# A change to a kernel

A Trainium2 kernel in Tile. Each change is traced through the code before it is run; then its result is given, and at the end why.

## The inputs

From the reference program:

~~~python
D_MODEL = 1024
BATCH = 1
SEQ = 256
DEPTH = 2
N_A = DEPTH // 2
N_B = DEPTH - N_A
N_HEADS = 8
HEAD_DIM = D_MODEL // (2 * N_HEADS)
V_DIM = 2 * HEAD_DIM
CONV_WIDTH = 3
N_GROUPS = 4
EXPERTS_PER_GROUP = 4
N_EXPERTS = N_GROUPS * EXPERTS_PER_GROUP
TOP_K = 2
D_EXPERT = D_MODEL // 2
Q_BLOCK = 128
EPS = 1e-6
NEG_INF = -1e30
kernel_name = "yoco_shortconv_diffattn_hmoe_adaln"
_drawn_inputs = setup_inputs
def setup_inputs(seed: int = 0) -> dict:
    key = jax.random.key(seed)
    ks = iter(jax.random.split(key, 40))
    D = D_MODEL
    f32 = jnp.float32
    def nrm(shape, s):
        return jax.random.normal(next(ks), shape, f32) * s
    return {
        "x": nrm((BATCH, SEQ, D), 1.0),
        "c": nrm((BATCH, D), 1.0),
        "mod_w": nrm((DEPTH, D, 6 * D), 0.5 * D ** -0.5),
        "mod_b": nrm((DEPTH, 6 * D), 0.02),
        "norm_mix_g": 1.0 + nrm((DEPTH, D), 0.02),
        "norm_ffn_g": 1.0 + nrm((DEPTH, D), 0.02),
        "conv_in_w": nrm((N_A, D, 3 * D), D ** -0.5),
        "conv_w": nrm((N_A, CONV_WIDTH, D), CONV_WIDTH ** -0.5),
        "conv_b": nrm((N_A, D), 0.02),
        "conv_out_w": nrm((N_A, D, D), D ** -0.5),
        "kv_mod_w": nrm((D, 2 * D), 0.5 * D ** -0.5),
        "kv_mod_b": nrm((2 * D,), 0.02),
        "kv_norm_g": 1.0 + nrm((D,), 0.02),
        "kv_w": nrm((D, 2 * D), D ** -0.5),
        "q_w": nrm((N_B, D, D), D ** -0.5),
        "lam_q1": nrm((N_B, HEAD_DIM), 0.1),
        "lam_k1": nrm((N_B, HEAD_DIM), 0.1),
        "lam_q2": nrm((N_B, HEAD_DIM), 0.1),
        "lam_k2": nrm((N_B, HEAD_DIM), 0.1),
        "subln_g": 1.0 + nrm((N_B, V_DIM), 0.02),
        "o_w": nrm((N_B, D, D), D ** -0.5),
        "router_group_w": nrm((DEPTH, D, N_GROUPS), D ** -0.5),
        "router_group_b": nrm((DEPTH, N_GROUPS), 0.01),
        "router_exp_w": nrm((DEPTH, D, N_EXPERTS), D ** -0.5),
        "router_exp_b": nrm((DEPTH, N_EXPERTS), 0.01),
        "exp_w1": nrm((DEPTH, N_EXPERTS, D, D_EXPERT), D ** -0.5),
        "exp_w3": nrm((DEPTH, N_EXPERTS, D, D_EXPERT), D ** -0.5),
        "exp_w2": nrm((DEPTH, N_EXPERTS, D_EXPERT, D), D_EXPERT ** -0.5),
        "final_norm_g": 1.0 + nrm((D,), 0.02),
    }
def setup_inputs(seed=0):
    import zlib
    import numpy as np
    out = dict(_drawn_inputs(seed))
    spreads = {}
    factors = {'norm_mix_g': 3.212,
     'norm_ffn_g': 3.769,
     'conv_b': 6.073,
     'kv_mod_b': 5.704,
     'kv_norm_g': 8.0,
     'lam_q1': 4.506,
     'lam_k1': 5.762,
     'lam_q2': 4.751,
     'lam_k2': 8.0,
     'subln_g': 7.807,
     'router_group_b': 6.49,
     'router_exp_b': 7.587,
     'final_norm_g': 2.743}
    for name, (base, spread) in spreads.items():
        noise = np.random.default_rng([zlib.crc32(name.encode()), seed]).standard_normal(out[name].shape)
        drawn = base * np.exp(spread * noise) if base else spread * noise
        out[name] = __import__('jax').numpy.asarray(drawn.astype(out[name].dtype))
    for name, factor in factors.items():
        out[name] = (out[name] * factor).astype(out[name].dtype)
    return out
~~~

## The kernel

This version passes the check below. Parts that the changes do not touch are left out, as marked.

~~~python
import math
from contextlib import ExitStack
import concourse.bass as bass
import concourse.tile as tile
from concourse import mybir
from concourse._compat import with_exitstack
from concourse.masks import make_identity
F32 = mybir.dt.float32
FR = mybir.dt.float32r
BF16 = mybir.dt.bfloat16
I32 = mybir.dt.int32
ALU = mybir.AluOpType
AF = mybir.ActivationFunctionType
AX = mybir.AxisListType
PSUM = bass.MemoryType.PSUM
D = 1024
S = 256
K = 8
NH = 8
NE = 16
CAP = 64
EPS = 1e-6
LAMBDA_INIT = 0.8 - 0.6 * math.exp(-0.3)
NW = 15
NT = 10
LA = 3
OV = 3, 6
@with_exitstack
def tile_yoco_trunk(ctx: ExitStack, tc: tile.TileContext,
# ... lines 30 to 34 left out
    PE, V, A, G = nc.tensor, nc.vector, nc.scalar, nc.gpsimd
    const = ctx.enter_context(tc.tile_pool(name="const", bufs=1))
    wp = ctx.enter_context(tc.tile_pool(name="wp", bufs=NW))
    bigp = ctx.enter_context(tc.tile_pool(name="bigp", bufs=4))
    rowp = ctx.enter_context(tc.tile_pool(name="rowp", bufs=2))
    p2k = ctx.enter_context(tc.tile_pool(name="p2k", bufs=NT))
    p1 = ctx.enter_context(tc.tile_pool(name="p1", bufs=1))
    sm = ctx.enter_context(tc.tile_pool(name="sm", bufs=1))
    acc = ctx.enter_context(tc.tile_pool(name="acc", bufs=7, space=PSUM))
    gvp = ctx.enter_context(tc.tile_pool(name="gvp", bufs=1, space=PSUM))
    ctx.enter_context(tc.manual_schedule())
    def ps(name):
        return acc.tile([128, 512], F32, name=name, tag="acc")
    def hi_part(hi, a):
        A.activation(hi, a, AF.Copy)
    def lo_part(eng, lo, a, hi):
        eng.tensor_tensor(lo, a, hi.bitcast(F32), op=ALU.subtract)
    def t2k(name, dt=F32, n=512):
        return p2k.tile([128, n], dt, name=name, tag="t2k")
    def pk(w):
        return w.rearrange("(p k) f -> p k f", p=128)
    def kp(w):
        return w.rearrange("(k p) f -> p k f", p=128)
    def half(h):
        return slice(512 * h, 512 * h + 512)
    stream = []
    def add(*ks, n=2):
        for i in range(n):
            for key, src in ks:
                m = src.shape[1] // n
                stream.append((key, i * m, src[:, i * m:i * m + m]))
    def vecs(key, n=8):
        src, i = vec_src[key], vec_at.setdefault(key, 0)
        for k in range(i, i + n):
            stream.append((("vec",) + key, k, pk(src)[:, k:k + 1]))
        vec_at[key] = i + n
    vec_src = {("mod", l, i): mod_w[l][:, 2048 * i:2048 * i + 2048] for l in range(2) for i in range(3)}
    vec_src["kvm", 0, 0] = kv_mod_w
    vec_at = {}
    def pair(l, n, last=False):
        es = (2 * n, 2 * n + 1)
        add(*((("w1", l, e), pk(exp_w1[l, e])) for e in es))
        add(*((("w3", l, e), pk(exp_w3[l, e])) for e in es), n=4 if last else 2)
        if last:
            for h in range(2):
                add(*((("w2", l, e, h), pk(exp_w2[l, e])[:, :, half(h)]) for e in es), n=2 + 2 * h)
        else:
            add(*((("w2", l, e), pk(exp_w2[l, e])) for e in es))
    CIN = [(blk, j) for j in range(2) for blk in "cvb"]
    GA = [("mod", 0, 1)] * 8 + [("mod", 0, 2)] * 8 + [("kvm", 0, 0)] * 8
    GAN = (1, 1), (1, 1), (1, 2), (2, 1), (1, 2), (2, 1), (1, 0), (1, 0)
    GB = [("mod", 1, 0)] * 8 + [("mod", 1, 1)] * 8 + [("mod", 1, 2)] * 8
    def halves(key, src, gs, n=(1, 1)):
        for i in range(2):
            stream.append((key, 4 * i, src[:, 4 * i:4 * i + 4]))
            for _ in range(n[i]):
                vecs(gs.pop(0), 1)
# ... lines 92 to 102 left out
    KVG = (2, 2), (2, 2), (1, 1), (1, 1)
# ... lines 104 to 110 left out
        for _ in range((4, 0)[i]):
# ... lines 112 to 114 left out
    where, size, tiles = {}, {}, {}
# ... lines 116 to 121 left out
    def upto(n):
        while nxt[0] < min(n, len(stream)):
            key, k0, src = stream[nxt[0]]
            kn, fn = src.shape[1:]
            if kn * fn < 2048:
                if part[1] == 2048:
                    part[:] = [wp.tile([128, 2048], F32, name="w"), 0]
                w = part[0][:, part[1]:part[1] + kn * fn].rearrange("p (n f) -> p n f", n=kn)
                part[1] += kn * fn
            else:
                w = wp.tile([128, kn, fn], F32, name="w")
# ... lines 133 to 138 left out
    front, last_read, spare = [0], [None], [0]
    def ahead():
        if last_read[0] is not None:
            left[last_read[0]] -= 1
            last_read[0] = None
        while front[0] < len(left) and left[front[0]] == 0:
            front[0] += 1
        upto(front[0] + NW - spare[0])
    def W(key, k):
        k0 = k - k % size[key]
        ahead()
        i = last_read[0] = where[key, k0]
        upto(i + 1)
        return tiles[key, k0][:, k - k0, :]
    prepared, order = {}, []
    def prepare(n):
        while len(prepared) < min(n, len(order)):
            kk = order[len(prepared)]
            w = W(*kk)
            hi, lo = t2k("whi", FR), t2k("wlo", FR)
            if kk[0][0] == "o" and kk[1] % 2 and kk[1] < 6:
                G.tensor_copy(hi, w)
            else:
                hi_part(hi, w)
            lo_part(V, lo, w, hi)
            prepared[kk] = hi, lo
    def parts(key, k):
        prepare(order.index((key, k)) + LA)
        return prepared[key, k]
    class Proj:
        def __init__(self, key, xh, xl, across, name):
            self.key, self.xh, self.xl, self.across = key, xh, xl, across
            self.p = [ps(name), ps(name)]
            if across:
                for p in self.p:
                    PE.matmul(p, lhsT=zero.to_broadcast([128, 128]), rhs=zero.to_broadcast([128, 512]),
                              start=True, stop=False)
        def step(self, k, tts=(0, 1)):
            wh, wl = parts(self.key, k)
            xh, xl = self.xh(k), self.xl(k)
            for i, (w, x) in enumerate(((wh, xh), (wh, xl), (wl, xh))):
                first, last = k + i == 0, k + i == K + 1
                if self.across:
                    for b in range(4):
                        PE.matmul(self.p[b // 2][:, 256 * (b % 2):256 * (b % 2) + 256],
                                  lhsT=w[:, 128 * b:128 * b + 128], rhs=x,
                                  start=False, stop=last and b % 2 == 1)
                else:
                    for tt in tts:
                        PE.matmul(self.p[tt], lhsT=x[:, 128 * tt:128 * tt + 128], rhs=w,
                                  start=first, stop=last)
    xs = const.tile([128, 2, D], F32, name="xs")
    R = const.tile([43, 512], F32, name="R")
    def to_R(r, src, pat):
        a = src.rearrange(pat, f=512)
        A.dma_start(R[r:r + a.shape[0], :], a)
    to_R(40, c, "o (r f) -> (o r) f")
    to_R(0, mod_b, "l (r f) -> (l r) f")
    for tt in range(2):
        nc.sync.dma_start(xs[:, tt], x[0, 128 * tt:128 * tt + 128, :])
    to_R(28, norm_mix_g, "l (r f) -> (l r) f")
    upto(3)
# ... lines 201 to 204 left out
    to_R(38, final_norm_g, "(r f) -> r f")
    ident = const.tile([128, 128], F32, name="ident")
    make_identity(nc, ident)
    neghalf = const.tile([128, 16], F32, name="neghalf")
    G.memset(neghalf, -0.5)
    zero = const.tile([128, 1], BF16, name="zero")
    G.memset(zero, 0.0)
    ones = const.tile([128, 128], F32, name="ones")
    G.memset(ones, 1.0)
    iot = const.tile([128, 128], F32, name="iot")
    G.iota(iot, pattern=[[1, 128]], base=0, channel_multiplier=0,
           allow_small_or_imprecise_dtypes=True)
    tri = const.tile([128, 128], F32, name="tri")
    G.iota(tri, pattern=[[-1, 128]], base=0, channel_multiplier=1,
           allow_small_or_imprecise_dtypes=True)
    G.tensor_scalar(tri, tri, 0.0, 1.0, op0=ALU.is_lt, op1=ALU.mult)
    low4 = const.tile([128, 4, 4], F32, name="low4")
    G.iota(low4, pattern=[[1, 4], [-1, 4]], base=0, channel_multiplier=0,
           allow_small_or_imprecise_dtypes=True)
    G.tensor_scalar(low4, low4, 0.0, 1.0, op0=ALU.is_gt, op1=ALU.mult)
    tmp = rowp.tile([128, D], F32, name="row")
    C33 = tmp[0:33, 0:128]
# ... lines 227 to 229 left out
    rb = const.tile([128, 2, 20], F32, name="rb")
# ... lines 231 to 244 left out
    Rc = const.tile([128, K, 21], F32, name="Rc")
    V.tensor_copy(Rc, pcol[:, 0:21 * K].rearrange("p (k v) -> p k v", k=K))
    cact = const.tile([128, K], F32, name="cact")
    A.activation(cact, Rc[:, :, 20], AF.Silu)
    class Vecs:
        def __init__(self, key, r):
            self.key, self.r, self.k, self.cols = ("vec",) + key, r, 0, {}
        def step(self):
            k = self.k
            if k == 0:
                self.p = gvp.tile([128, 512], F32, name="pg")
                for j in range(4):
                    PE.matmul(self.p[32 * j:32 * j + 32], lhsT=ident[0:42, self.r + j:self.r + j + 1].to_broadcast([42, 32]),
                              rhs=R[0:42], start=True, stop=False)
            w = W(self.key, k)
            for j in range(4):
                PE.matmul(self.p[32 * j:32 * j + 32], lhsT=cact[:, k:k + 1].to_broadcast([128, 32]),
                          rhs=w[:, half(j)], start=False, stop=k == K - 1)
            self.k += 1
            if self.k == K:
                self.rows = p1.tile([128, 512], F32, name="vrow")
                A.activation(self.rows, self.p, AF.Copy)
                for v in self.want:
                    self.column(v)
        def column(self, v):
            c = self.cols[v] = sm.tile([128, K], F32, name="pcs", bufs=4)
            for h in range(2):
                G.dma_start(c[64 * h:64 * h + 64], self.rows[32 * (2 * v + h):32 * (2 * v + h) + 1])
        def columns(self):
            p = ps("pcl")
            for k in range(K):
                for h in range(2):
                    PE.matmul(p[64 * h:64 * h + 64, 2 * k:2 * k + 2], lhsT=self.rows[:, k::8],
                              rhs=ident[:, 32 * h:32 * h + 65:64], start=True, stop=True)
            for v in range(2):
                self.cols[v] = p[:, v:2 * K:2]
        def row(self, v):
            row = rowp.tile([128, D], F32, name="row")
            for h in range(2):
                p = ps("pr")
                j = 32 * (2 * v + h)
                PE.matmul(p, lhsT=ident[:, j:j + 1].to_broadcast([128, 128]), rhs=self.rows, start=True, stop=True)
                A.activation(row[:, half(h)], p, AF.Copy)
            return row
    def mod_vecs(l, i, want):
        v = Vecs(("mod", l, i), 12 * l + 4 * i)
        v.want = want
        return v
    def shift_scale(prefix, sh, sc, gidx):
        gsc = const.tile([128, K], F32, name=prefix + "gs")
        V.scalar_tensor_tensor(gsc, sc, 1.0, Rc[:, :, gidx], op0=ALU.add, op1=ALU.mult)
        s = const.tile([128, K], F32, name=prefix + "sh")
        V.tensor_copy(s, sh)
        return s, gsc
    def row_bias(p, r, **kw):
        PE.matmul(p, lhsT=ident[0:42, r:r + 1].to_broadcast([42, 128]), rhs=R[0:42], **kw)
    class Norm:
        def __init__(self):
            self.ss = sm.tile([128, 2, 2], F32, name="ss", bufs=2)
        def square(self, tt, h):
            A.activation(t2k("sq"), xs[:, tt, half(h)], AF.Square, accum_out=self.ss[:, tt, h:h + 1])
        def rstd(self):
            ms = sm.tile([128, 2], F32, name="ms", bufs=2)
            V.tensor_add(ms, self.ss[:, :, 0], self.ss[:, :, 1])
            V.tensor_scalar(ms, ms, 1.0 / D, EPS, op0=ALU.mult, op1=ALU.add)
            rstd = sm.tile([128, 2], F32, name="rstd", bufs=2)
            G.tensor_tensor(rstd, ms, neghalf[:, 0:2], op=ALU.pow)
            return rstd
        def parts(self, xh, xl, rstd):
            for tt in range(2):
                A.activation(xh[:, tt], xs[:, tt], AF.Copy, scale=rstd[:, tt:tt + 1])
            return [lambda tt=tt, h=h: V.scalar_tensor_tensor(
                xl[:, tt, half(h)], xs[:, tt, half(h)], rstd[:, tt:tt + 1],
                xh[:, tt, half(h)].bitcast(F32), op0=ALU.mult, op1=ALU.subtract)
                for tt in range(2) for h in range(2)]
        def apply(self):
            rstd = self.rstd()
            xn = bigp.tile([128, 2, D], F32, name="xn", tag="big")
            V.tensor_scalar(xn[:, 0], xs[:, 0], rstd[:, 0:1], None, op0=ALU.mult)
            A.activation(xn[:, 1], xs[:, 1], AF.Copy, scale=rstd[:, 1:2])
            return xn
    def transposed(xn, k2):
        p = ps("ph")
        for kk in range(2):
            for tt in range(2):
                PE.transpose(p[:, 256 * kk + 128 * tt:256 * kk + 128 * tt + 128],
                             xn[:, tt, 2 * k2 + kk::8], ident)
        return p
    def pairs(p):
        return p.rearrange("p (k t) -> p k t", k=2)
    def modulate(h, mod, k, on_v, src=None):
        sh, gsc = mod
        src = h if src is None else src
        if on_v:
            V.tensor_scalar(h, src, gsc[:, k:k + 1], sh[:, k:k + 1], op0=ALU.mult, op1=ALU.add)
        else:
            A.activation(h, src, AF.Identity, scale=gsc[:, k:k + 1], bias=sh[:, k:k + 1])
    def split(xh, xl, x, eng):
        hi_part(xh, x)
        lo_part(eng, xl, x, xh)
    def router_ready(l, sh, gsc):
        p = ps("prs")
        for k in range(K):
            PE.matmul(p[:, 0:20], lhsT=sh[:, k:k + 1].to_broadcast([128, 128]), rhs=rw[:, l, k, 0:20],
                      start=k == 0, stop=k == K - 1)
        V.tensor_add(rb[:, l], rb[:, l], p[:, 0:20])
        V.tensor_tensor(rw[:, l], rw[:, l], gsc[:, :, None].to_broadcast([128, K, 32]), op=ALU.mult)
    def route(l, norm, fill):
        xT = bigp.tile([128, 2, K, 128], F32, name="xT", tag="big")
        xhl = [bigp.tile([128, 2, D], FR, name=n, tag="big") for n in ("xh", "xl")]
        pts = []
        for tt in range(2):
# ... lines 357 to 368 left out
        rstd = norm.rstd()
        lows = norm.parts(*xhl, rstd)
        lp = ps("lp")
        lq = p2k.tile([128, S], F32, name="lq", tag="t2k")
        lt = ps("lt")
        for tt in range(2):
# ... lines 375 to 380 left out
        for tt in range(2):
            PE.transpose(lt[:, 128 * tt:128 * tt + 128], lq[:, 128 * tt:128 * tt + 128], ident)
        fill()
        lg = sm.tile([128, 2, 20], F32, name="lg")
        V.tensor_reduce(lg, lt[:, 0:S].rearrange("p (t j n) -> p t n j", t=2, j=4)[:, :, 0:20],
                        axis=AX.X, op=ALU.add)
        for t in range(2):
            V.scalar_tensor_tensor(lg[:, t], lg[:, t], rstd[:, t:t + 1], rb[:, l], op0=ALU.mult, op1=ALU.add)
        r4 = lg.rearrange("p t (g e) -> p (t g) e", e=4)
        b4 = [128, 10, 4, 4]
        mine, other = r4[:, :, :, None].to_broadcast(b4), r4[:, :, None, :].to_broadcast(b4)
        ahead = p1.tile(b4, F32, name="ahead", tag="ohc", bufs=4)
        tie = p1.tile(b4, F32, name="tie", tag="ohc", bufs=4)
        V.tensor_tensor(ahead, other, mine, op=ALU.subtract)
        V.scalar_tensor_tensor(tie, ahead, 0.0, low4[:, None, :, :].to_broadcast(b4),
                               op0=ALU.is_equal, op1=ALU.mult)
        V.scalar_tensor_tensor(ahead, ahead, 0.0, tie, op0=ALU.is_gt, op1=ALU.add)
        rank = sm.tile([128, 2, 20], F32, name="rank")
        V.tensor_reduce(rank.rearrange("p t (g e) -> p (t g) e", e=4), ahead, axis=AX.X, op=ALU.add)
        ohg = sm.tile([128, 2, 4], F32, name="ohg")
        V.tensor_scalar(ohg, rank[:, :, 0:4], 1.0, None, op0=ALU.is_lt)
        sel = sm.tile([128, 3, NE], F32, name="sel")
        for t in range(2):
            V.scalar_tensor_tensor(sel[:, t].rearrange("p (g e) -> p g e", g=4),
                                   rank[:, t, 4:20].rearrange("p (g e) -> p g e", g=4), 2.0,
                                   ohg[:, t, :, None].to_broadcast([128, 4, 4]),
                                   op0=ALU.is_lt, op1=ALU.mult)
        pp = ps("pp")
        PE.matmul(pp[:, 0:32], lhsT=tri, rhs=sel[:, 0:2].rearrange("p t e -> p (t e)"),
                  start=True, stop=False)
        PE.matmul(pp[:, 16:32], lhsT=ones, rhs=sel[:, 0], start=False, stop=True)
        fill()
        lows.pop(0)()
        posm = sm.tile([128, 2, NE], F32, name="posm")
        V.scalar_tensor_tensor(posm.rearrange("p t e -> p (t e)"), pp[:, 0:32], 1.0,
                               sel[:, 0:2].rearrange("p t e -> p (t e)"), op0=ALU.add, op1=ALU.mult)
        V.tensor_scalar(posm, posm, -1.0, None, op0=ALU.add)
        G.tensor_tensor(sel[:, 2], sel[:, 0], sel[:, 1], op=ALU.add)
        def weights():
            r4 = lg.rearrange("p t (g e) -> p (t g) e", e=4)
            m5 = sm.tile([128, 10, 1], F32, name="m5")
            V.tensor_reduce(m5, r4, axis=AX.X, op=ALU.max)
            ex = sm.tile([128, 2, 20], F32, name="ex")
# ... lines 424 to 430 left out
            den = sm.tile([128, 2, 5], F32, name="den")
            V.tensor_reduce(den.rearrange("p t g -> p (t g)"), e4, axis=AX.X, op=ALU.add)
            V.reciprocal(den, den)
            V.tensor_mul(ohg, ohg, den[:, :, 1:5])
            V.tensor_mul(ohg, ohg, den[:, :, 0:1].to_broadcast([128, 2, 4]))
            comb = sm.tile([128, 2, NE], F32, name="comb")
            c4 = [128, 2, 4, 4]
            V.tensor_mul(comb.rearrange("p t (g e) -> p t g e", g=4),
                         ex[:, :, 4:20].rearrange("p t (g e) -> p t g e", g=4),
                         ohg[:, :, :, None].to_broadcast(c4))
            return comb
        return xhl, lows, posm, weights, sel[:, 2]
    def most(tot):
        pp = ps("pp")
        PE.matmul(pp[:, 0:16], lhsT=ones, rhs=tot, start=True, stop=True)
        cnt = sm.tile([128, 1], F32, name="cnt")
        V.tensor_reduce(cnt, pp[:, 0:16], axis=AX.X, op=ALU.max)
        cnti = sm.tile([128, 1], I32, name="cnti")
        V.tensor_copy(cnti, cnt)
        return cnti
    class Gather:
        def __init__(self, m, xhl, posm, comb, mod):
            self.m, self.xhl, self.comb, self.mod = m, xhl, comb, mod
            self.oh = p1.tile([128, 2, 8, CAP], FR, name="ohe")
            for tt in range(2):
                V.tensor_tensor(self.oh[:, tt], iot[:, None, 0:CAP].to_broadcast([128, 8, CAP]),
                                posm[:, tt, 8 * m:8 * m + 8][:, :, None].to_broadcast([128, 8, CAP]),
                                op=ALU.is_equal)
            self.xg = [bigp.tile([128, K, 4 * CAP], F32, name="xg", tag="big") for _ in range(2)]
        def part(self, k0, n):
            pgx = [ps("pgx") for _ in range(n)]
            for i, x in enumerate(self.xhl):
                for p, k in zip(pgx, range(k0, k0 + n)):
                    for tt in range(2):
                        PE.matmul(p, lhsT=x[:, tt, k::8], rhs=self.oh[:, tt].rearrange("p e s -> p (e s)"),
                                  start=i + tt == 0, stop=i + tt == 2)
                    if i == 1:
                        for q in range(2):
                            modulate(self.xg[q][:, k], self.mod, k, q == 0, p[:, 256 * q:256 * q + 256])
        def back(self, q):
            oh = self.oh.bitcast(F32)
            st = p2k.tile([128, 2, S], FR, name="sct", tag="t2k")
            cs = sm.tile([128, 2], F32, name="cs", bufs=2)
# ... lines 474 to 487 left out
    def moe_up(l, n, xg, nm, mid=None):
        es = (2 * n, 2 * n + 1)
        p = ps("p" + nm)
        for k in range(K):
            for i in range(2):
                c = 64 * (2 * (n % 2) + i)
                PE.matmul(p[64 * i:64 * i + 64], lhsT=xg[:, k, c:c + 64],
                          rhs=W((nm, l, es[i]), k), start=k == 0, stop=k == K - 1)
            if k == 3 and mid is not None:
                mid()
        return p
    def moe_hid(pw1, pw3):
        s = t2k("silu")
        A.activation(s, pw1, AF.Silu)
        V.tensor_mul(s, s, pw3)
        return s
    def moe_hid_T(hid):
        p = ps("pht")
        for k in range(4):
            PE.transpose(p[:, 128 * k:128 * k + 128], hid[:, k::4], ident)
        hT = p2k.tile([128, 4, 128], F32, name="hidT", tag="t2k")
        A.activation(hT, p.rearrange("p (k s) -> p k s", k=4), AF.Copy)
        return hT
    def moe_down(l, n, hT, cs, row, st):
        es = (2 * n, 2 * n + 1)
        ys = []
        py = [ps("py") for _ in range(2)]
# ... lines 515 to 531 left out
        return ys, st
    def moe_scatter(ys, st, then=None, hs=(0, 1)):
        for h in hs:
            for tt in range(2):
                p = ps("psx")
                sel = st[:, 128 * tt:128 * tt + 128]
                if len(ys[h]) == 1:
                    PE.matmul(p, lhsT=sel.bitcast(F32), rhs=ys[h][0], start=True, stop=True)
                else:
                    for i, v in enumerate(ys[h]):
                        PE.matmul(p, lhsT=sel, rhs=v, start=i == 0, stop=i == 1)
                V.tensor_add(xs[:, tt, half(h)], xs[:, tt, half(h)], p)
                if then is not None:
                    then(tt, h)
    def moe_overflow(l, xhl, posm, comb, cnti, sh, gsc, row):
        v = nc.values_load(cnti[0:1, 0:1], min_val=0, max_val=S)
        with tc.If(v > CAP):
            with tc.For_i(0, NE, 1) as ei:
                pc = sm.tile([128, 2, 1], F32, name="ovp")
                cc = sm.tile([128, 2, 1], F32, name="ovc")
                V.tensor_copy(pc, posm[:, :, bass.ds(ei, 1)])
                V.tensor_copy(cc, comb[:, :, bass.ds(ei, 1)])
                pb = sm.tile([128, 2, 1], F32, name="ovb")
                oh = p1.tile([128, 2, 128], FR, name="ovo", tag="ohc", bufs=4)
                sc = p1.tile([128, 2, 128], F32, name="ovs", tag="ohc", bufs=4)
                xw = wp.tile([128, 2 * D], F32, name="w")
                xg, wt2 = xw[:, 0:D].rearrange("p (k s) -> p k s", k=K), xw[:, D:2 * D]
                st = p2k.tile([128, S], F32, name="ovst", tag="t2k")
                wt = wp.tile([128, 2 * D], F32, name="w")
                shd = p2k.tile([128, 2, 128], F32, name="ovsl", tag="t2k")
                s, hd = shd[:, 0], shd[:, 1]
                y = t2k("ovy0"), t2k("ovy1")
                V.tensor_scalar(pb, pc, float(-CAP), None, op0=ALU.add)
                with tc.For_i(0, 2, 1):
                    for tt in range(2):
                        V.tensor_scalar(oh[:, tt], iot[:, 0:128], pb[:, tt], None, op0=ALU.is_equal)
                        V.tensor_scalar(sc[:, tt], oh[:, tt].bitcast(F32), cc[:, tt], None, op0=ALU.mult)
                    V.tensor_scalar(pb, pb, -128.0, None, op0=ALU.add)
                    for k4 in range(2):
# ... lines 571 to 618 left out
    def moe(l, norm, sh, gsc, rows, fill, then):
        fill()
        xhl, lows, posm, comb, tot = route(l, norm, fill)
        comb = [comb]
        gs = {}
        def gather(m, k0, n):
            if k0 == 0:
                gs[m] = Gather(m, xhl, posm, comb, (sh, gsc))
                while lows:
                    lows.pop(0)()
            gs[m].part(k0, n)
        def rest():
            gather(0, 4, 4)
            comb[0] = comb[0]()
        gather(0, 0, 4)
        late = None
        for n in range(8):
            last = l == 1 and n == 7
            spare[0] = 2 if OV[l] - 2 < n <= OV[l] else 3 if l == 0 and n > 5 else 0
            g, q = gs[n // 4], n // 2 % 2
            pw1 = moe_up(l, n, g.xg[q], "w1", rest if n == 0 else None)
            if n in (5, 6):
                fill()
            if last and late is not None:
                moe_scatter(*late)
            pw3 = moe_up(l, n, g.xg[q], "w3")
            hid = moe_hid(pw1, pw3)
            if late is not None and not last:
                moe_scatter(*late, hs=(0,))
            if n == 0:
                fill()
                st, cs = g.back(0)
            hT = moe_hid_T(hid)
            if late is not None and not last:
                moe_scatter(*late, hs=(1,))
            if n == 3:
                gather(1, 0, 4)
                gather(1, 4, 4)
            late = moe_down(l, n, hT, cs, rows["f"], st[:, n % 2])
            if n % 2 and n < 7:
                st, cs = gs[(n + 1) // 4].back((n + 1) // 2 % 2)
            if n == max(0, OV[l] - 2):
                cnti = most(tot)
            if l == 0 and n == 7:
                prepare(len(prepared) + 3)
            if n == OV[l]:
                ahead()
                moe_overflow(l, xhl, posm, comb[0], cnti, sh, gsc, rows["f"])
        moe_scatter(*late, then, (1,) if l == 1 else (0, 1))
    norm = Norm()
    for tt in range(2):
# ... lines 670 to 672 left out
    hT = bigp.tile([128, K, S], F32, name="hT", tag="big")
# ... lines 674 to 683 left out
    hTh, hTl = (bigp.tile([128, K, S], FR, name=n, tag="big") for n in ("hTh", "hTl"))
# ... lines 685 to 692 left out
    rw = const.tile([128, 2, K, 32], F32, name="rw")
    G.memset(rw, 0.0)
    lsum = const.tile([128, 2], F32, name="lsum")
    cw = const.tile([128, 33], F32, name="cw")
    def conv_columns():
        p = ps("pcv")
        PE.transpose(p[:, 0:33], C33, ident[0:33, 0:33])
        V.tensor_copy(cw, p[:, 0:33])
    def small_rows():
        p = ps("prb")
        PE.matmul(p[:, 0:296], lhsT=ident[0:43, 42:43].to_broadcast([43, 128]), rhs=R[:, 0:296],
                  start=True, stop=True)
        V.tensor_copy(rb, p[:, 0:40].rearrange("p (l n) -> p l n", l=2))
        V.tensor_copy(lamv, p[:, 40:296].rearrange("p (i n) -> p i n", i=4))
        V.tensor_mul(lamv[:, 0:4:2], lamv[:, 0:4:2], lamv[:, 1:4:2])
        V.tensor_reduce(lsum, lamv[:, 0:4:2], axis=AX.X, op=ALU.add)
        for l in range(2):
            G.tensor_copy(rw[:, l, :, 0:4], rg[:, l].rearrange("p (k n) -> p k n", k=K))
            G.tensor_copy(rw[:, l, :, 4:20], re[:, l].rearrange("p (k n) -> p k n", k=K))
    vb, vc = mod_vecs(0, 1, (1,)), mod_vecs(0, 2, (0,))
    vk = Vecs(("kvm", 0, 0), 24)
    vk.want = 0, 1
    gv = [vb.step] * K + [vc.step] * K + [vk.step] * 2
    taps = []
    def tick(k, n):
        for _ in range(2):
            if taps:
                taps.pop(0)()
        if k % 4 == 3:
            for _ in range(n):
                gv.pop(0)()
    yT = bigp.tile([128, K, S], F32, name="yT", tag="big")
    yTh, yTl = hTh, hTl
    def tap(z, zc, ch, d):
        if d == 0:
            V.tensor_scalar(zc, z, cw[:, 16 + ch:17 + ch], cw[:, 24 + ch:25 + ch], op0=ALU.mult, op1=ALU.add)
        else:
            t = 2 - d
            V.scalar_tensor_tensor(zc[:, d:S], z[:, 0:S - d], cw[:, 8 * t + ch:8 * t + ch + 1],
                                   zc[:, d:S], op0=ALU.mult, op1=ALU.add)
    for i, (blk, j) in enumerate(CIN):
        if blk == "c":
            czs = bigp.tile([128, 2, 4, S], F32, name="czs", tag="big")
# ... lines 736 to 759 left out
    for k in (4, 6):
        split(yTh[:, k:k + 2], yTl[:, k:k + 2], yT[:, k:k + 2], V)
    def residual(p, row, norm, tt, h):
        t = t2k("t")
        V.tensor_mul(t, p, row[:, half(h)])
        (V if h else G).tensor_tensor(xs[:, tt, half(h)], xs[:, tt, half(h)], t, op=ALU.add)
        norm.square(tt, h)
    norm = Norm()
    for h in range(2):
        pr = Proj(("cout", h), lambda k: yTh[:, k], lambda k: yTl[:, k], False, "po")
        for k in range(K):
            if h == 0 or k < 6:
                pr.step(k)
            tick(k, GAN[6 + h][k // 4])
            if (h, k) == (0, 5):
                rows = {"f": vc.row(1)}
            if (h, k) == (1, 5):
                sh, gsc = shift_scale("f0", vb.cols[1], vc.cols[0], 16)
                router_ready(0, sh, gsc)
        for tt in range(2):
            if h == 1:
                for k in (6, 7):
                    pr.step(k, (tt,))
            residual(pr.p[tt], rowa, norm, tt, h)
    kvmod = []
    fl = [vk.step, lambda: [vk.step() for _ in range(4)], vk.step, lambda: kvmod.extend(shift_scale("kv", vk.cols[0], vk.cols[1], 18))]
    def fill0():
        if fl:
            fl.pop(0)()
    normB = Norm()
    order.extend((("kv", j), k) for j in range(4) for k in range(K))
    order.extend((("q", j), k) for j in range(2) for k in range(K))
    order.extend((("o", h), k) for k in range(6) for h in range(2))
    order.extend((("o", h), k) for h in range(2) for k in range(6, 8))
    moe(0, norm, sh, gsc, rows, fill0, normB.square)
    xn = normB.apply()
    hh, hl = (bigp.tile([128, K, S], FR, name=n, tag="big") for n in ("hh", "hl"))
    qh = wp.tile([128, K, S], F32, name="w")
# ... lines 798 to 808 left out
    kT = bigp.tile([128, NH, S], F32, name="kT", tag="big")
    vv = bigp.tile([128, 2, D], F32, name="vv", tag="big")
    scratch = wp.tile([128, 2048], F32, name="w")
    prb = scratch[:, 0:1536].rearrange("p (h i n) -> p h i n", h=2, i=2)
    dist, maskb = scratch[:, 1536:1792], scratch[:, 1792:2048]
    G.iota(dist, pattern=[[-1, S]], base=128, channel_multiplier=1,
           allow_small_or_imprecise_dtypes=True)
    G.tensor_scalar(maskb, dist, 0.0, -8e30, op0=ALU.is_lt, op1=ALU.mult)
    G.tensor_scalar(dist, dist, -8.0, None, op0=ALU.mult)
    G.tensor_tensor(dist, dist, maskb, op=ALU.add)
    va, vb, vc = (mod_vecs(1, i, w) for i, w in enumerate(((0, 1), (1,), (0,))))
# ... lines 820 to 844 left out
    nlam = sm.tile([128, 1], F32, name="nlam")
    V.scalar_tensor_tensor(nlam, lsum[:, 1:2], -LAMBDA_INIT, lsum[:, 0:1], op0=ALU.add, op1=ALU.subtract)
    subc = sm.tile([128, 1], F32, name="subc")
    V.tensor_scalar(subc, cw[:, 32:33], 1.0 - LAMBDA_INIT, None, op0=ALU.mult)
    qT = wp.tile([128, NH, S], F32, name="w")
    oT, oTh, oTl = kT, hh, hl
    cols = {1: slice(0, 256), 0: slice(256, 384)}
    scs, sts, aTs, pos, ons = {}, {}, {}, {}, {}
    def q_chunk(j):
        return Proj(("q", j), lambda k: hh[:, k], lambda k: hl[:, k], True, "pq")
    def q_done(j, pr):
        for u in range(2):
            h = 4 * j + 2 * u
            A.activation(qT[:, h:h + 2], pr.p[u].rearrange("p (b t) -> p b t", b=2), AF.Copy)
    biases = {}
    def head_bias(h):
        biases[h] = p1.tile([128, S], F32, name="bias", tag="ohc", bufs=4)
        G.tensor_scalar(biases[h], dist, 2.0 ** (-8.0 * (h + 1) / NH), None, op0=ALU.mult)
    def scores(h):
        scs[h] = ps("psc0"), ps("psc1")
        for qb in (1, 0):
            for i, p in enumerate(scs[h]):
                PE.matmul(p[:, cols[qb]], lhsT=qT[64 * i:64 * i + 64, h, 128 * qb:128 * qb + 128],
                          rhs=kT[64 * i:64 * i + 64, h, 0:128 * (qb + 1)], start=True, stop=True)
    def biased(h):
        pr = prb[:, h % 2]
        st = sts[h] = sm.tile([128, 4, 4], F32, name="sms", bufs=4)
        for qb in (1, 0):
            for i, p in enumerate(scs[h]):
                V.tensor_tensor_reduce(pr[:, i, cols[qb]], p[:, cols[qb]], biases[h][:, S - 128 * (qb + 1):S],
                                       scale=0.125, scalar=-3.0e38, op0=ALU.add, op1=ALU.max,
                                       accum_out=st[:, 0, 2 * qb + i:2 * qb + i + 1])
        V.tensor_scalar(st[:, 1], st[:, 0], -1.0, None, op0=ALU.mult)
    def exps(h):
        pr, st = prb[:, h % 2], sts[h]
        for qb in (1, 0):
            for i in range(2):
                c = 2 * qb + i
                A.activation(pr[:, i, cols[qb]], pr[:, i, cols[qb]], AF.Exp, bias=st[:, 1, c:c + 1],
                             accum_out=st[:, 2, c:c + 1])
    def combine(h):
        pr, st = prb[:, h % 2], sts[h]
        V.reciprocal(st[:, 3], st[:, 2])
        V.scalar_tensor_tensor(st[:, 1, 0:2], st[:, 3, 1:4:2], nlam, st[:, 2, 0:4:2], op0=ALU.mult, op1=ALU.mult)
        for qb in (1, 0):
            V.scalar_tensor_tensor(pr[:, 0, cols[qb]], pr[:, 1, cols[qb]], st[:, 1, qb:qb + 1],
                                   pr[:, 0, cols[qb]], op0=ALU.mult, op1=ALU.add)
    def probs_T(h):
        p = ps("paT")
        for b in range(3):
            PE.transpose(p[:, 128 * b:128 * b + 128], prb[:, h % 2, 0, 128 * b:128 * b + 128], ident)
        aT = p2k.tile([128, 3, 128], F32, name="aT", tag="t2k")
        A.activation(aT, p[:, 0:384].rearrange("p (b q) -> p b q", b=3), AF.Copy)
        aTs[h] = aT
    def attend(h):
        aT = aTs[h]
        po = pos[h] = ps("poo")
        hs = slice(128 * h, 128 * h + 128)
        PE.matmul(po[:, 0:128], lhsT=aT[:, 2], rhs=vv[:, 0, hs], start=True, stop=True)
        PE.matmul(po[:, 128:256], lhsT=aT[:, 0], rhs=vv[:, 0, hs], start=True, stop=False)
        PE.matmul(po[:, 128:256], lhsT=aT[:, 1], rhs=vv[:, 1, hs], start=False, stop=True)
        o = ons[h] = p1.tile([128, 2, 128], F32, name="on", tag="ohc", bufs=4)
        for t in range(2):
            A.activation(o[:, t], po[:, 128 * t:128 * t + 128], AF.Square,
                         scale=sts[h][:, 3, 2 * t:2 * t + 1], accum_out=sts[h][:, 0, t:t + 1])
    def head_rstd(h):
        st = sts[h]
        V.tensor_scalar(st[:, 0, 0:2], st[:, 0, 0:2], 1.0 / 128, EPS, op0=ALU.mult, op1=ALU.add)
        G.tensor_tensor(st[:, 1, 2:4], st[:, 0, 0:2], neghalf[:, 0:2], op=ALU.pow)
        G.tensor_tensor(st[:, 0, 2:4], st[:, 1, 2:4], st[:, 3, 0:4:2], op=ALU.mult)
    def head_norm(h):
        for t in range(2):
            A.activation(ons[h][:, t], pos[h][:, 128 * t:128 * t + 128], AF.Copy,
                         scale=sts[h][:, 0, 2 + t:3 + t])
    def head_T(h):
        p = ps("pot")
        for t in range(2):
            PE.transpose(p[:, 128 * t:128 * t + 128], ons[h][:, t], ident)
        V.tensor_scalar(oT[:, h], p[:, 0:S], subc, None, op0=ALU.mult)
    def head_hi(h):
        hi_part(oTh[:, h], oT[:, h])
    def head_lo(h):
        lo_part(V, oTl[:, h], oT[:, h], oTh[:, h])
    def when(f, h):
        if 0 <= h < NH:
            f(h)
# ... lines 931 to 965 left out
    head_lo(NH - 1)
    sh, gsc = shift_scale("f1", vb.cols[1], vc.cols[0], 17)
    router_ready(1, sh, gsc)
    for h in range(2):
        for tt in range(2):
            for k in (6, 7):
                po2[h].step(k, (tt,))
            residual(po2[h].p[tt], rowa, norm, tt, h)
    spare[0] = 0
    rows = {}
    frow = rowp.tile([128, D], F32, name="row")
    def final_row(h):
        p = ps("pf")
        row_bias(p, 38 + h, start=True, stop=True)
        A.activation(frow[:, half(h)], p, AF.Copy)
    fl1 = [lambda: None, lambda: rows.update(f=vc.row(1)), lambda: None, lambda: None,
           lambda: final_row(0), lambda: final_row(1)]
    def fill1():
        if fl1:
            fl1.pop(0)()
    ss = sm.tile([128, 2, 2], F32, name="ss", bufs=2)
    ms = sm.tile([128, 2], F32, name="ms", bufs=2)
    def then1(tt, h):
        A.activation(t2k("sq"), xs[:, tt, half(h)], AF.Square, accum_out=ss[:, tt, h:h + 1])
        if h == 0:
            G.tensor_tensor(xs[:, tt, half(0)], xs[:, tt, half(0)], frow[:, half(0)], op=ALU.mult)
            return
        if tt == 0:
            return
        rstd = sm.tile([128, 2], F32, name="rstd", bufs=2)
        for t in range(2):
            m = ms[:, t:t + 1]
            V.tensor_add(m, ss[:, t, 0:1], ss[:, t, 1:2])
            V.tensor_scalar(m, m, 1.0 / D, EPS, op0=ALU.mult, op1=ALU.add)
            G.tensor_tensor(rstd[:, t:t + 1], m, neghalf[:, 0:1], op=ALU.pow)
        o = bigp.tile([128, 2, D], F32, name="xo", tag="big")
        for t in range(2):
            V.scalar_tensor_tensor(o[:, t, half(1)], xs[:, t, half(1)], rstd[:, t:t + 1], frow[:, half(1)],
                                   op0=ALU.mult, op1=ALU.mult)
            A.activation(o[:, t, half(0)], xs[:, t, half(0)], AF.Copy, scale=rstd[:, t:t + 1])
            for h2 in (1, 0):
                nc.sync.dma_start(out[0, 128 * t:128 * t + 128, half(h2)], o[:, t, half(h2)])
    moe(1, norm, sh, gsc, rows, fill1, then1)
_INS = ['x', 'c', 'mod_w', 'mod_b', 'norm_mix_g', 'norm_ffn_g', 'conv_in_w', 'conv_w', 'conv_b',
        'conv_out_w', 'kv_mod_w', 'kv_mod_b', 'kv_norm_g', 'kv_w', 'q_w', 'lam_q1', 'lam_k1',
        'lam_q2', 'lam_k2', 'subln_g', 'o_w', 'router_group_w', 'router_group_b',
        'router_exp_w', 'router_exp_b', 'exp_w1', 'exp_w3', 'exp_w2', 'final_norm_g']
_OUTS = [((1, 256, 1024), 'float32')]
def kernel(**inputs):
# ... lines 1015 to 1021 left out
    for name in _INS:
        a = _np.ascontiguousarray(inputs[name])
        arrays[f"in_{name}_dram"] = a
        args.append(nc.dram_tensor(f"in_{name}_dram", a.shape, _mybir.dt.from_np(a.dtype),
                                   kind="ExternalInput").ap())
    for i, (shape, dtype) in enumerate(_OUTS):
        args.append(nc.dram_tensor(f"out_{i}_dram", shape, _mybir.dt.from_np(_np.dtype(dtype)),
# ... lines 1029 to 1034 left out
~~~

## The check

Each version is built for the chip and then run in the instruction-level simulator with its race detector on. The run must end, and the outputs must be finite and agree with the reference within bounds. A version can fail by a data race, a semaphore race, a deadlock, NaN or inf, wrong values, a read of memory that it has not written, or a refusal by the build. The simulator fills memory that was never written with NaN and refuses most reads of bytes that still belong to an earlier tile. Tile gives a tile its slot at its first write; tiles of one tag take their slots in the order in which the code first writes them, while other ready work may be reordered; a deadlock over slots is found when the kernel is built.

## Change 1, to the kernel above

~~~diff
--- before.py
+++ after.py
@@ -21,9 +21,9 @@
 CAP = 64
 EPS = 1e-6
 LAMBDA_INIT = 0.8 - 0.6 * math.exp(-0.3)
-NW = 15
-NT = 10
-LA = 3
+NW = 16
+NT = 9
+LA = 2
 OV = 3, 6
 @with_exitstack
 def tile_yoco_trunk(ctx: ExitStack, tc: tile.TileContext,
@@ -36,7 +36,7 @@
     const = ctx.enter_context(tc.tile_pool(name="const", bufs=1))
     wp = ctx.enter_context(tc.tile_pool(name="wp", bufs=NW))
     bigp = ctx.enter_context(tc.tile_pool(name="bigp", bufs=4))
-    rowp = ctx.enter_context(tc.tile_pool(name="rowp", bufs=2))
+    rowp = ctx.enter_context(tc.tile_pool(name="rowp", bufs=1))
     p2k = ctx.enter_context(tc.tile_pool(name="p2k", bufs=NT))
     p1 = ctx.enter_context(tc.tile_pool(name="p1", bufs=1))
     sm = ctx.enter_context(tc.tile_pool(name="sm", bufs=1))
@@ -205,11 +205,11 @@
     to_R(38, final_norm_g, "(r f) -> r f")
     ident = const.tile([128, 128], F32, name="ident")
     make_identity(nc, ident)
-    neghalf = const.tile([128, 16], F32, name="neghalf")
+    neghalf = const.tile([128, 2], F32, name="neghalf")
     G.memset(neghalf, -0.5)
     zero = const.tile([128, 1], BF16, name="zero")
     G.memset(zero, 0.0)
-    ones = const.tile([128, 128], F32, name="ones")
+    ones = const.tile([128, 1], F32, name="ones")
     G.memset(ones, 1.0)
     iot = const.tile([128, 128], F32, name="iot")
     G.iota(iot, pattern=[[1, 128]], base=0, channel_multiplier=0,
@@ -218,7 +218,7 @@
     G.iota(tri, pattern=[[-1, 128]], base=0, channel_multiplier=1,
            allow_small_or_imprecise_dtypes=True)
     G.tensor_scalar(tri, tri, 0.0, 1.0, op0=ALU.is_lt, op1=ALU.mult)
-    low4 = const.tile([128, 4, 4], F32, name="low4")
+    low4 = const.tile([128, 4, 4], BF16, name="low4")
     G.iota(low4, pattern=[[1, 4], [-1, 4]], base=0, channel_multiplier=0,
            allow_small_or_imprecise_dtypes=True)
     G.tensor_scalar(low4, low4, 0.0, 1.0, op0=ALU.is_gt, op1=ALU.mult)
@@ -267,7 +267,7 @@
                 for v in self.want:
                     self.column(v)
         def column(self, v):
-            c = self.cols[v] = sm.tile([128, K], F32, name="pcs", bufs=4)
+            c = self.cols[v] = sm.tile([128, K], F32, name="pcs", bufs=3)
             for h in range(2):
                 G.dma_start(c[64 * h:64 * h + 64], self.rows[32 * (2 * v + h):32 * (2 * v + h) + 1])
         def columns(self):
@@ -389,8 +389,8 @@
         r4 = lg.rearrange("p t (g e) -> p (t g) e", e=4)
         b4 = [128, 10, 4, 4]
         mine, other = r4[:, :, :, None].to_broadcast(b4), r4[:, :, None, :].to_broadcast(b4)
-        ahead = p1.tile(b4, F32, name="ahead", tag="ohc", bufs=4)
-        tie = p1.tile(b4, F32, name="tie", tag="ohc", bufs=4)
+        ahead = p1.tile(b4, F32, name="ahead", tag="ohc", bufs=3)
+        tie = p1.tile(b4, F32, name="tie", tag="ohc", bufs=3)
         V.tensor_tensor(ahead, other, mine, op=ALU.subtract)
         V.scalar_tensor_tensor(tie, ahead, 0.0, low4[:, None, :, :].to_broadcast(b4),
                                op0=ALU.is_equal, op1=ALU.mult)
@@ -408,7 +408,7 @@
         pp = ps("pp")
         PE.matmul(pp[:, 0:32], lhsT=tri, rhs=sel[:, 0:2].rearrange("p t e -> p (t e)"),
                   start=True, stop=False)
-        PE.matmul(pp[:, 16:32], lhsT=ones, rhs=sel[:, 0], start=False, stop=True)
+        PE.matmul(pp[:, 16:32], lhsT=ones.to_broadcast([128, 128]), rhs=sel[:, 0], start=False, stop=True)
         fill()
         lows.pop(0)()
         posm = sm.tile([128, 2, NE], F32, name="posm")
@@ -442,7 +442,7 @@
         return xhl, lows, posm, weights, sel[:, 2]
     def most(tot):
         pp = ps("pp")
-        PE.matmul(pp[:, 0:16], lhsT=ones, rhs=tot, start=True, stop=True)
+        PE.matmul(pp[:, 0:16], lhsT=ones.to_broadcast([128, 128]), rhs=tot, start=True, stop=True)
         cnt = sm.tile([128, 1], F32, name="cnt")
         V.tensor_reduce(cnt, pp[:, 0:16], axis=AX.X, op=ALU.max)
         cnti = sm.tile([128, 1], I32, name="cnti")
@@ -552,14 +552,14 @@
                 V.tensor_copy(pc, posm[:, :, bass.ds(ei, 1)])
                 V.tensor_copy(cc, comb[:, :, bass.ds(ei, 1)])
                 pb = sm.tile([128, 2, 1], F32, name="ovb")
-                oh = p1.tile([128, 2, 128], FR, name="ovo", tag="ohc", bufs=4)
-                sc = p1.tile([128, 2, 128], F32, name="ovs", tag="ohc", bufs=4)
+                oh = p1.tile([128, 2, 128], FR, name="ovo", tag="ohc", bufs=3)
+                sc = p1.tile([128, 2, 128], F32, name="ovs", tag="ohc", bufs=3)
                 xw = wp.tile([128, 2 * D], F32, name="w")
                 xg, wt2 = xw[:, 0:D].rearrange("p (k s) -> p k s", k=K), xw[:, D:2 * D]
-                st = p2k.tile([128, S], F32, name="ovst", tag="t2k")
+                ov = t2k("ovst")
+                st = ov[:, 0:S]
                 wt = wp.tile([128, 2 * D], F32, name="w")
-                shd = p2k.tile([128, 2, 128], F32, name="ovsl", tag="t2k")
-                s, hd = shd[:, 0], shd[:, 1]
+                s, hd = ov[:, S:S + 128], ov[:, S + 128:S + 256]
                 y = t2k("ovy0"), t2k("ovy1")
                 V.tensor_scalar(pb, pc, float(-CAP), None, op0=ALU.add)
                 with tc.For_i(0, 2, 1):
@@ -637,7 +637,7 @@
             spare[0] = 2 if OV[l] - 2 < n <= OV[l] else 3 if l == 0 and n > 5 else 0
             g, q = gs[n // 4], n // 2 % 2
             pw1 = moe_up(l, n, g.xg[q], "w1", rest if n == 0 else None)
-            if n in (5, 6):
+            if n == 7:
                 fill()
             if last and late is not None:
                 moe_scatter(*late)
@@ -660,7 +660,7 @@
             if n == max(0, OV[l] - 2):
                 cnti = most(tot)
             if l == 0 and n == 7:
-                prepare(len(prepared) + 3)
+                prepare(len(prepared) + 2)
             if n == OV[l]:
                 ahead()
                 moe_overflow(l, xhl, posm, comb[0], cnti, sh, gsc, rows["f"])
@@ -771,8 +771,6 @@
             if h == 0 or k < 6:
                 pr.step(k)
             tick(k, GAN[6 + h][k // 4])
-            if (h, k) == (0, 5):
-                rows = {"f": vc.row(1)}
             if (h, k) == (1, 5):
                 sh, gsc = shift_scale("f0", vb.cols[1], vc.cols[0], 16)
                 router_ready(0, sh, gsc)
@@ -781,8 +779,8 @@
                 for k in (6, 7):
                     pr.step(k, (tt,))
             residual(pr.p[tt], rowa, norm, tt, h)
-    kvmod = []
-    fl = [vk.step, lambda: [vk.step() for _ in range(4)], vk.step, lambda: kvmod.extend(shift_scale("kv", vk.cols[0], vk.cols[1], 18))]
+    kvmod, rows = [], {}
+    fl = [vk.step, lambda: rows.update(f=vc.row(1)) or [vk.step() for _ in range(4)], vk.step, lambda: kvmod.extend(shift_scale("kv", vk.cols[0], vk.cols[1], 18))]
     def fill0():
         if fl:
             fl.pop(0)()
@@ -858,7 +856,7 @@
             A.activation(qT[:, h:h + 2], pr.p[u].rearrange("p (b t) -> p b t", b=2), AF.Copy)
     biases = {}
     def head_bias(h):
-        biases[h] = p1.tile([128, S], F32, name="bias", tag="ohc", bufs=4)
+        biases[h] = p1.tile([128, S], F32, name="bias", tag="ohc", bufs=3)
         G.tensor_scalar(biases[h], dist, 2.0 ** (-8.0 * (h + 1) / NH), None, op0=ALU.mult)
     def scores(h):
         scs[h] = ps("psc0"), ps("psc1")
@@ -903,7 +901,7 @@
         PE.matmul(po[:, 0:128], lhsT=aT[:, 2], rhs=vv[:, 0, hs], start=True, stop=True)
         PE.matmul(po[:, 128:256], lhsT=aT[:, 0], rhs=vv[:, 0, hs], start=True, stop=False)
         PE.matmul(po[:, 128:256], lhsT=aT[:, 1], rhs=vv[:, 1, hs], start=False, stop=True)
-        o = ons[h] = p1.tile([128, 2, 128], F32, name="on", tag="ohc", bufs=4)
+        o = ons[h] = p1.tile([128, 2, 128], F32, name="on", tag="ohc", bufs=3)
         for t in range(2):
             A.activation(o[:, t], po[:, 128 * t:128 * t + 128], AF.Square,
                          scale=sts[h][:, 3, 2 * t:2 * t + 1], accum_out=sts[h][:, 0, t:t + 1])
@@ -973,22 +971,27 @@
             residual(po2[h].p[tt], rowa, norm, tt, h)
     spare[0] = 0
     rows = {}
-    frow = rowp.tile([128, D], F32, name="row")
+    frow = []
     def final_row(h):
         p = ps("pf")
         row_bias(p, 38 + h, start=True, stop=True)
-        A.activation(frow[:, half(h)], p, AF.Copy)
+        frow.append(t2k("frow"))
+        A.activation(frow[h], p, AF.Copy)
     fl1 = [lambda: None, lambda: rows.update(f=vc.row(1)), lambda: None, lambda: None,
-           lambda: final_row(0), lambda: final_row(1)]
+           lambda: [final_row(h) for h in range(2)]]
     def fill1():
         if fl1:
             fl1.pop(0)()
     ss = sm.tile([128, 2, 2], F32, name="ss", bufs=2)
     ms = sm.tile([128, 2], F32, name="ms", bufs=2)
+    xo = []
     def then1(tt, h):
-        A.activation(t2k("sq"), xs[:, tt, half(h)], AF.Square, accum_out=ss[:, tt, h:h + 1])
+        if not xo:
+            xo.append(bigp.tile([128, 2, D], F32, name="xo", tag="big"))
+        o = xo[0]
+        A.activation(o[:, tt, half(h)], xs[:, tt, half(h)], AF.Square, accum_out=ss[:, tt, h:h + 1])
         if h == 0:
-            G.tensor_tensor(xs[:, tt, half(0)], xs[:, tt, half(0)], frow[:, half(0)], op=ALU.mult)
+            G.tensor_tensor(xs[:, tt, half(0)], xs[:, tt, half(0)], frow[0], op=ALU.mult)
             return
         if tt == 0:
             return
@@ -998,9 +1001,8 @@
             V.tensor_add(m, ss[:, t, 0:1], ss[:, t, 1:2])
             V.tensor_scalar(m, m, 1.0 / D, EPS, op0=ALU.mult, op1=ALU.add)
             G.tensor_tensor(rstd[:, t:t + 1], m, neghalf[:, 0:1], op=ALU.pow)
-        o = bigp.tile([128, 2, D], F32, name="xo", tag="big")
         for t in range(2):
-            V.scalar_tensor_tensor(o[:, t, half(1)], xs[:, t, half(1)], rstd[:, t:t + 1], frow[:, half(1)],
+            V.scalar_tensor_tensor(o[:, t, half(1)], xs[:, t, half(1)], rstd[:, t:t + 1], frow[1],
                                    op0=ALU.mult, op1=ALU.mult)
             A.activation(o[:, t, half(0)], xs[:, t, half(0)], AF.Copy, scale=rstd[:, t:t + 1])
             for h2 in (1, 0):
~~~

### Trace

1. The diff, hunk by hunk.
- `NW` 15→16, `NT` 10→9, `LA` 3→2: slots of `wp`, slots of tag `t2k`, and how far `prepare` runs ahead.
- `rowp` goes from 2 slots to 1 (tag `row`, 4 KiB).
- `neghalf` becomes [128,2], `ones` [128,1] with `to_broadcast` in two matmuls, and `low4` BF16.
- `pcs` goes from 4 to 3 slots, and `ohc` from 4 to 3 at all six printed uses.
- The overflow block takes `st`, `s`, `hd` from one `t2k` tile `ov`.
- The fill at n in (5, 6) becomes one at n == 7. The explicit `prepare` takes 2.
- `vc.row(1)` moves from cout step (0,5) into `fl[1]`.
- `frow` becomes two `t2k` tiles. `xo` is made at the first `then1` call and takes the Square output.

2. Does SBUF still fit? The delta, padded to 32 bytes: wp +8192, rowp −4096, p2k −2048, ohc −1024, ones −480, neghalf −32, low4 −32, pcs −32, so +448.
The printed total before: const 15872 (xs 8192, R 2048, rw 2048, ident, ones, iot and tri 2048, Rc 672, five shift_scale pairs 320, the rest 544), wp 122880, bigp 32768, rowp 8192, p2k 20480, p1 10240 (vrow 2048, ohe 4096, ohc 4096), sm 1952.
The sum is 212384, and 212832 after the change. The Trainium skill (SBUF page) gives about 208 KiB usable, which is 212992 bytes. Next to nothing is left, less any small tile in elided lines. A 1 KiB `lamv` of its own would already have broken the old version, so it must alias something. The sum fits narrowly, and some risk remains.

3. Are the shrunken constants legal and right? `neghalf` is read only as `[:, 0:2]` and `[:, 0:1]` in printed lines. `ones.to_broadcast([128, 128])` is a stationary operand of partition count 128 and free step 0, the form `cact[:, k:k + 1].to_broadcast([128, 32])` also has. Every element is 1.0, so column sums are unchanged.
`low4` holds −3..3, then 0 or 1, all exact in bf16. It is written by GpSimd in SBUF and read by VectorE, whose compute is fp32 internally, with an fp32 output. The tie values do not change.

4. Does one `row` slot close a cycle? The row tiles are tmp, rowa, f(0), rowa(1), f(1).
f(0) was made while `residual` still had to read rowa. Now `fl[1]` runs at the second fill, inside `route`, after all four residuals and their `V.tensor_mul(t, p, row[:, half(h)])`. For the slot, ScalarE's write of f(0) waits on earlier reads.
The old frow would have been a further row tile while f(1) was read; it has left the pool. rowa(1) comes after `moe(0...)` ends its reads of f(0). tmp is read through `C33` in `conv_columns`; its call is elided.

5. Is `vc.rows` still intact when `vc.row(1)` reads it? `vrow` has one slot, and vk writes it at its eighth step. vk makes 2 steps in `gv`, 1 in fl[0], 4 in fl[1] and 1 in fl[2]. The row is taken in fl[1] before the four steps, so at most seven vk steps have been made. The vrow write follows in fl[2].
`rows.update(...)` returns None, so `or` evaluates the list. `moe_down` is called with `rows["f"]` at n = 0, after the fill calls at the start and in `route`. The dict is the one passed to `moe(0, ...)`; the later `rows = {}` comes after that call.

6. Layer 1 fills: start, two in route, n == 0, then n == 7. These are five calls for five entries of `fl1`; the fifth makes both halves of frow. `frow[0]` is read in `then1` with h == 0, after the n == 7 fill. The h = 0 scatter of the last pair is in elided lines of moe_down, which is called later than that fill. `frow[1]` is written at the same fill.

7. `pcs` with 3 slots: tiles vb1, vc0, vk0, vk1, va0, va1, vb1', vc0'. vk1, the fourth, needs the slot of vb1 or vc0, both read by `shift_scale("f0", ...)` at (1,5), before fl[2]. vb1' follows the reads of vk0 and vk1 in fl[3]. vc0' needs the slot of va0 or va1, whose shift_scale lies in elided lines but must feed the q projection. No printed line makes a cycle.

8. `t2k` with 9 slots, at the overflow of n = 3. Taking hi and lo for both halves, `ys` holds 4, the old sct 1, and the next sct from `back` 1, so 6. The overflow now adds ov, ovy0, ovy1, making 9. Before it added four, making 10 of 10. The demand drops exactly with NT.
ov columns: `st` 0..255, `s` 256..383, `hd` 384..511. They are disjoint and fill 512.

9. `t2k` at the last pair of layer 1: late ys 4, sct 1, frow 2 makes 7. `moe_scatter(*late)` then frees 4, before silu and hidT. With a new ys of up to 4 the live count is sct 1, frow 2, hidT 1, ys 4, which is 8. The Square output no longer takes a `t2k` slot, so nothing follows that needs a ninth.
The prepare at l = 0, n = 7 now asks for 4 tiles instead of 6, two fewer against one slot fewer.

10. `t2k` in the last o steps: k = 6 and 7 are both reused for tt = 1, and LA = 2 prepares one pair beyond k = 7. That is 6 tiles plus `t` and `sq`, so 8. With LA = 3 it was 10 of 10. `parts` still prepares the asked entry, since index + 2 exceeds the index.

11. `ohc` with 3 slots: route needs 2 and overflow 2. In attention, bias lives from `head_bias` to `biased`, and `on` from `attend` to `head_T`. The interleaving is in elided lines 931 to 965, so whether four overlap cannot be counted. Two biases and one `on` would fit.

12. `wp` with 16 slots: `upto(front[0] + NW - spare[0])` grows with the pool, so reserved slots stay at `spare`.

13. Early `xo`: a bigp slot must be free. The two xg of Gather 1 are last read by `moe_up` at n = 7. xh and xl are last read by the overflow at n = 6. `then1` comes after both. The Square output in `o[:, tt, half(h)]` is scratch, later fully overwritten by the V write for half 1 and the A write for half 0 before each DMA. Tile orders the write after write across ScalarE and VectorE. The accumulator `ss` is unchanged.
Banks at n = 7: pw1, two pf, then psx are within the seven of acc.

14. Weighing: the reductions match demand (9 of 9 in the overflow, 8 at the o tail), and the moved row read is closed by the order of fl[1] before fl[2]. The riskiest new access is the f(0) write into the single row slot, closed by the residual reads before `moe(0, ...)`. What remains open is the elided attention schedule for `ohc` (a deadlock) and the narrow space. The forecast is that the version passes.

Verdict before the run: it passes the check (chance of passing: 77 in 100).

### Result

The version passed the check.

## Why change 1 passed

A near version deadlocked:

~~~text
DeadlockException: Deadlock detected!
Tile row_1399 (needed by I-1402, InstActivation from kernel.py::287) is waiting for a slot of tag 'row' (without tag= or offset=, a tile's tag is its name) of pool 'rowp' (bufs=1); all of that tag's slots are held by row_1015.
Tile w_1416 (needed by I-1417, InstDMACopy from kernel.py::133) is waiting for a slot of tag 'w' (without tag= or offset=, a tile's tag is its name) of pool 'wp' (bufs=16); all of that tag's slots are held by w_1038, w_1060, w_1110, w_1132, w_1144, w_1202, w_1226, w_1234, w_1288, w_1324, w_1356, w_1377, w_897, w_903, w_953, w_981.
[cut]
~~~

From that version to this one (the hunks that bear on the fault; 15 others are left out):

~~~diff
--- before.py
+++ after.py
@@ -772,6 +772,4 @@
                 pr.step(k)
             tick(k, GAN[6 + h][k // 4])
-            if (h, k) == (0, 5):
-                rows = {"f": vc.row(1)}
             if (h, k) == (1, 5):
                 sh, gsc = shift_scale("f0", vb.cols[1], vc.cols[0], 16)
@@ -782,6 +780,6 @@
                     pr.step(k, (tt,))
             residual(pr.p[tt], rowa, norm, tt, h)
-    kvmod = []
-    fl = [vk.step, lambda: [vk.step() for _ in range(4)], vk.step, lambda: kvmod.extend(shift_scale("kv", vk.cols[0], vk.cols[1], 18))]
+    kvmod, rows = [], {}
+    fl = [vk.step, lambda: rows.update(f=vc.row(1)) or [vk.step() for _ in range(4)], vk.step, lambda: kvmod.extend(shift_scale("kv", vk.cols[0], vk.cols[1], 18))]
     def fill0():
         if fl:
~~~

With `rowp` at one slot, the change could most easily break where `vc.row(1)` is written while `rowa` is still wanted. `residual(pr.p[tt], rowa, norm, tt, h)` multiplies by `row[:, half(h)]` for both halves, the last time after the h = 1 loop of the cout projection.

The near version also had `bufs=1` for `rowp` but kept `rows = {"f": vc.row(1)}` at `(h, k) == (0, 5)`, before any residual. Its message says that `row_1399`, needed by I-1402, an InstActivation from `kernel.py::287`, waits for the slot held by `row_1015`. Counted from the hunk headers, that is `A.activation(row[:, half(h)], p, AF.Copy)` in `row`. The holder is likely `rowa`, which the message does not name. ScalarE cannot pass the write, and the squares and later weight splits stand behind it, so the 16 `w` tiles likely stay held as a consequence.

The passing version calls `rows.update(f=vc.row(1))` in the second entry of `fl`, which runs inside `moe(0, ...)` after all four residuals. `vc.rows` still holds its data there: vk has made three of its eight steps, and only the eighth writes `vrow` again. The deciding rule, that with one slot a tile's first write waits while an earlier tile of the tag holds it, comes from the message and the check's own text.

On a chip. No chip run of this version is shown, and a pass in the simulator leaves that open.

The trace in hindsight. The forecast was right. Step 4 decided it, naming the pair that likely deadlocked in the near version; step 5 closed the matching `vrow` risk, where seven is a loose bound and the code gives three.
Step 13 is false in "The two xg of Gather 1 are last read by `moe_up` at n = 7": by `n // 2 % 2`, q = 0 is last read at n = 5 and only q = 1 at n = 7. Its conclusion stands.
The sums of step 2 recount to 212384 and 212832; that `lamv` aliases something was a guess. Steps 7, 8, 9 and 11 rested partly on left-out lines. The pass settles the open doubts about space and about three `ohc` slots, for the build.

To carry over. When a change cuts a pool to one slot, list that tag's tiles in first-write order and check that each tile's last read is issued before the next tile's first write, together with whatever source the moved write still reads.
